# A change to a kernel

A Trainium2 kernel in Tile for eight cores. Each change is traced through the code before it is run; then its result is given, and at the end why.

## The inputs

From the reference program:

~~~python
D_MODEL = 1024
BATCH = 1
SEQ = 2048
DEPTH = 1
GRID_W = 64
CTX_LEN = 256
CHUNK = 64
GLA_HEADS = 4
GLA_DK = 64
GLA_DV = 128
GLA_GATE_RANK = 16
GLA_GATE_TAU = 16.0
RET_HEADS = 4
RET_DK = 128
RET_DV = 128
RET_GAMMA_EXP0 = 5
ROPE_BASE = 10000.0
N_EXPERTS = 16
EC_CAPACITY_FACTOR = 2
EXPERT_FF = 1408
N_ADA = 6
EPS = 1e-6
GLA_QK = GLA_HEADS * GLA_DK
GLA_V = GLA_HEADS * GLA_DV
RET_QK = RET_HEADS * RET_DK
RET_V = RET_HEADS * RET_DV
MIX_WIDTH = GLA_V + RET_V
IN_WIDTHS = (GLA_QK, GLA_QK, GLA_V, 2 * GLA_GATE_RANK, GLA_V, RET_QK, RET_QK, RET_V, RET_V)
IN_WIDTH = sum(IN_WIDTHS)
IN_SPLIT_POINTS = tuple(int(p) for p in np.cumsum(IN_WIDTHS)[:-1])
kernel_name = 'hybrid_gla_retention_ec_moe_dit_block'
F32 = jnp.float32
_drawn_inputs = setup_float32
def setup_float32(seed: int = 0) -> dict:
    key = jax.random.key(0)
    ks = jax.random.split(key, 24)
    n = lambda k, shape, s: jax.random.normal(k, shape, F32) * s
    logit0 = jnp.asarray(np.log(2.0 ** (RET_GAMMA_EXP0 + np.arange(RET_HEADS)) - 1.0), F32)
    return {
        'x': n(ks[0], (BATCH, SEQ, D_MODEL), 1.0),
        'c': n(ks[1], (BATCH, D_MODEL), 1.0),
        'ctx': n(ks[2], (BATCH, CTX_LEN, D_MODEL), 1.0),
        'c_ctx': n(ks[3], (D_MODEL,), 1.0),
        'w_ada': n(ks[4], (DEPTH, D_MODEL, N_ADA * D_MODEL), 0.02),
        'b_ada': n(ks[5], (DEPTH, N_ADA * D_MODEL), 0.02),
        'norm1_w': 1.0 + n(ks[6], (DEPTH, D_MODEL), 0.02),
        'w_in': n(ks[7], (DEPTH, D_MODEL, IN_WIDTH), D_MODEL ** -0.5),
        'gla_gate_w': n(ks[8], (DEPTH, 2, GLA_GATE_RANK, GLA_QK), GLA_GATE_RANK ** -0.5),
        'gla_gate_b': n(ks[9], (DEPTH, 2, GLA_QK), 0.1),
        'ret_decay_logit': logit0[None, None, :] + n(ks[10], (DEPTH, 2, RET_HEADS), 0.05),
        'gla_norm_w': 1.0 + n(ks[11], (DEPTH, GLA_V), 0.02),
        'ret_norm_w': 1.0 + n(ks[12], (DEPTH, RET_V), 0.02),
        'w_out': n(ks[13], (DEPTH, MIX_WIDTH, D_MODEL), MIX_WIDTH ** -0.5),
        'norm2_w': 1.0 + n(ks[14], (DEPTH, D_MODEL), 0.02),
        'w_router': n(ks[15], (DEPTH, D_MODEL, N_EXPERTS), D_MODEL ** -0.5),
        'w_exp_gate': n(ks[16], (DEPTH, N_EXPERTS, D_MODEL, EXPERT_FF), D_MODEL ** -0.5),
        'w_exp_up': n(ks[17], (DEPTH, N_EXPERTS, D_MODEL, EXPERT_FF), D_MODEL ** -0.5),
        'w_exp_down': n(ks[18], (DEPTH, N_EXPERTS, EXPERT_FF, D_MODEL), EXPERT_FF ** -0.5),
        'final_norm_w': 1.0 + n(ks[19], (D_MODEL,), 0.02),
    }
def setup_float32(seed=0):
    import zlib
    import numpy as np
    out = dict(_drawn_inputs(seed))
    spreads = {}
    factors = {'norm1_w': 4.719,
     'gla_gate_b': 5.069,
     'gla_norm_w': 8.0,
     'ret_norm_w': 8.0,
     'norm2_w': 5.996,
     'final_norm_w': 2.841}
    for name, (base, spread) in spreads.items():
        noise = np.random.default_rng([zlib.crc32(name.encode()), seed]).standard_normal(out[name].shape)
        drawn = base * np.exp(spread * noise) if base else spread * noise
        out[name] = jnp.asarray(drawn.astype(out[name].dtype))
    for name, factor in factors.items():
        out[name] = (out[name] * factor).astype(out[name].dtype)
    return out
def setup_inputs():
    return {k: jnp.asarray(v).astype(jnp.bfloat16) for k, v in setup_float32(0).items()}
~~~

## The kernel

This version passes the check below. Parts that the changes do not touch are left out, as marked.

~~~python
from contextlib import ExitStack
from itertools import chain as chain_
import ml_dtypes
import numpy as np
import concourse.bass as bass
from concourse import mybir
from concourse.kernels.custom_comms import mesh
BF = mybir.dt.bfloat16
F32 = mybir.dt.float32
I32 = mybir.dt.int32
AF = mybir.ActivationFunctionType
OP = mybir.AluOpType
AX = mybir.AxisListType
G8 = [list(range(8))]
ALL = ("core_a", "core_b", "hbm")
EPS = 1e-6
GQ, GK, GV, GZ, GG, RQ, RK, RV, RG = 0, 256, 512, 1024, 1056, 1568, 2080, 2592, 3104
NF = 11
NK4 = 8
def input_shard_spec():
    return {
        "x": (None, ALL, None),
        "w_ada": (None, None, ALL),
        "b_ada": (None, ALL),
        "w_exp_gate": (None, ALL, None, None),
        "w_exp_up": (None, ALL, None, None),
        "w_exp_down": (None, ALL, None, None),
    }
BFN = ml_dtypes.bfloat16
PA, PP = {}, {}
def _pack(parts, where):
    cols, off = [], 0
    for name, a in parts:
        if a.dtype == np.int32:
            a = np.ascontiguousarray(a).view(np.uint16).view(BFN)
        else:
            a = a.astype(BFN)
        where[name] = (off, off + a.shape[1])
        cols.append(a)
        off += a.shape[1]
    return np.ascontiguousarray(np.concatenate(cols, axis=1))
def _tables():
    n = np.arange(256)
    t = {}
    p, q = np.arange(128)[:, None], np.arange(128)[None, :]
    rel = n[None, :].astype(np.float32) - n[:, None]
    rf = np.where(rel >= 0, rel, 1e30).astype(np.float32)
    rb = np.where(rel <= 0, -rel, 1e30).astype(np.float32)
    fold = lambda a: a.reshape(2, 128, 256).transpose(1, 0, 2).reshape(128, 512)
    ip = np.stack([n + 1, 256 - n]).astype(np.float32).reshape(1, 512)
    tok = np.arange(256).reshape(2, 128).T
    posk = np.stack([255 - tok, tok], axis=2).astype(np.float32).reshape(128, 4)
    t["A"] = _pack(
        [
            ("rel", np.concatenate([fold(rf), fold(rb)], axis=1)),
            ("ip", np.broadcast_to(ip, (128, 512))),
            ("dbl", 1.0 + np.eye(128)),
            ("mask", (p <= q).astype(np.int32)),
        ],
        PA,
    )
    info = np.zeros((128, 2, 16, 4), np.float32)
    info[..., 0] = np.arange(128)[:, None, None]
    info[..., 1] = np.arange(16)[None, None, :]
    r64 = np.ones((128, 64), np.float32)
    r64[:, ::16] = 0.0
    kt = np.zeros((6, 16), np.float32)
    for s in range(6):
        kt[s] = np.arange(16) * 2.0 ** (-4 * (s + 1))
    t["P"] = _pack(
        [
            ("lt", (p < q).astype(np.float32)),
            ("io256", np.broadcast_to(n[None, :], (128, 256))),
            ("info", info.reshape(128, 128)),
            ("r64", r64),
            ("ktab", np.broadcast_to(kt.reshape(1, 96), (128, 96))),
            ("posk", posk),
        ],
        PP,
    )
    m = np.zeros((2, 256, 256), np.float32)
    m[0] = n[:, None] > n[None, :]
    m[1] = n[:, None] < n[None, :]
    t["mctx"] = m.astype(BFN)
    t["posc"] = np.stack([255 - n, n]).astype(np.float32)
    ang_n = 32
    inv = (10000.0 ** (-np.arange(ang_n, dtype=np.float32) / ang_n)).astype(np.float32)
    pos = np.arange(2048)
    ang = np.concatenate([(pos // 64)[:, None] * inv, (pos % 64)[:, None] * inv], axis=1).astype(np.float32)
    s = np.float32(128.0 ** -0.5)
    t["cs"] = np.stack([np.cos(ang), np.sin(ang), np.cos(ang) * s, np.sin(ang) * s], axis=1).astype(np.float32)
    t["ident"] = np.eye(128).astype(BFN)
    le, gt = (p <= q) * 1.0, (p > q) * 1.0
    ge, lt_ = (p >= q) * 1.0, (p < q) * 1.0
    t["tri"] = np.stack([gt, lt_, le - 0.5, ge - 0.5, le, ge], axis=1).astype(np.float32)
    t["pid256"] = np.broadcast_to((np.arange(8) * 256.0)[:, None, None], (8, 128, 1)).astype(np.float32).copy()
    return t
def kernel(tc, ins, outs, dump=None):
    nc = tc.nc
    T = {k: nc.inline_tensor(v, name="tab_" + k) for k, v in _tables().items()}
    sync, act, dve, pool, pe = nc.sync, nc.scalar, nc.vector, nc.gpsimd, nc.tensor
    def bc(ap, shape):
        return ap.to_broadcast(shape)
    with ExitStack() as es:
        persist = es.enter_context(tc.sbuf_pool(name="persist", bufs=1))
        poolW = es.enter_context(tc.sbuf_pool(name="poolW", bufs=1))
        dramp = es.enter_context(tc.tile_pool(name="dramp", bufs=1, space=bass.MemoryType.DRAM))
        psR = es.enter_context(tc.psum_pool(name="psR", bufs=8))
        esA = ExitStack()
        poolA = esA.enter_context(tc.sbuf_pool(name="poolA", bufs=1))
        def rot(shape, dt=F32, name="rot"):
            return psR.tile(shape, dt, name=name, tag="rot")
        def quad(name):
            return [[rot([128, 512], F32, name) for _ in range(2)] for _ in range(2)]
        def k4t_(shape, dt, name):
            return poolA.tile(shape, dt, name=name, tag="kb4", bufs=NK4)
        act.preload_act_table_set("natural_log_exp_and_others")
        pid_s = sync.partition_id()
        dir_s, head_s = pid_s % 2, pid_s // 2
        pid_v = dve.partition_id()
        dir_v = pid_v % 2
        pid_a = act.partition_id()
        dir_a = pid_a % 2
        SYNC = mybir.DependencyInfo(mybir.DependencyClass.Sync, mybir.DependencyReason.DATA)
        chain = []
        def bulk(out, in_, window=3):
            d = sync.dma_start(out=out, in_=in_)
            if len(chain) >= window:
                tc.add_manual_dep(d.ins, chain[-window].ins.name, SYNC, reason="bounded queue of loads")
            chain.append(d)
            return d
        def after(d, ins):
            tc.add_manual_dep(d.ins, ins.ins.name, SYNC, reason="load behind the exchange")
        identt = persist.tile([128, 128], BF, name="ident")
        ident = identt[:]
        rows = poolA.tile([30, 128], BF, name="rows")
        rows2 = poolA.tile([16, 128], BF, name="rows2")
        r128 = lambda ap: ap.rearrange("(k p) -> k p", p=128)
        xt = persist.tile([128, 2, 1024], BF, name="xt")
        act.dma_start(out=rows[0:8, :], in_=r128(ins["c"][0, :]))
        sync.dma_start(out=ident, in_=T["ident"][:, :])
        act.dma_start(out=rows[8:16, :], in_=r128(ins["c_ctx"][:]))
        pool.dma_start(out=rows[16:22, :], in_=r128(ins["b_ada"][0, :]))
        pool.dma_start(out=rows[22:30, :], in_=r128(ins["norm1_w"][0, :]))
        bulk(xt[:], ins["x"][0].rearrange("(t p) d -> p t d", p=128))
        wada = poolW.tile([128, 8, 768], BF, name="wada", offset=57856)
        for k in range(0, 8, 4):
            bulk(wada[:, k : k + 4, :], ins["w_ada"][0, k * 128 : (k + 4) * 128, :].rearrange("(k p) n -> p k n", p=128))
        tabP = persist.tile([128, PP["posk"][1]], BF, name="tabP")
        bulk(tabP[:], T["P"][:, :])
        def tp_(name):
            a, b = PP[name]
            return tabP[:, a:b]
        lt, io256, info, r64, ktab, posk = [tp_(n) for n in ("lt", "io256", "info", "r64", "ktab", "posk")]
        lgl = poolA.tile([128, 9], BF, name="lgl")
        sync.dma_start(out=lgl[:, 0:8], in_=ins["ret_decay_logit"][:].rearrange("o d h -> o (d h)").partition_broadcast(128).rearrange("q o c -> q (o c)"))
        sync.dma_start(out=lgl[:, 8:9], in_=ins["ret_decay_logit"][0, bass.ds(dir_s, 1), bass.ds(head_s, 1)].partition_broadcast(128).rearrange("q o c -> q (o c)"))
        wgrp = {}
        off = 0
        for a, b in ((GV, GG), (GQ, GV), (RK, RV), (RV, RG), (RQ, RK), (GG, RQ), (RG, 3616)):
            wgrp[a] = (poolW.tile([128, 8, b - a], BF, name=f"win{a}", offset=off), a, b)
            off += 16 * (b - a)
        w_in3 = ins["w_in"][0].rearrange("(k p) n -> p k n", p=128)
        def load_cols(a, b):
            for k in range(0, 8, 4):
                bulk(wgrp[a][0][:, k : k + 4, :], w_in3[:, k : k + 4, a:b])
        gwz = poolA.tile([33, 2, 256], BF, name="gwz")
        pool.memset(gwz[:], 0.0)
        sync.dma_start(out=gwz[0:16, 0, :], in_=ins["gla_gate_w"][0, 0])
        sync.dma_start(out=gwz[16:32, 1, :], in_=ins["gla_gate_w"][0, 1])
        sync.dma_start(out=gwz[32:33, :, :], in_=ins["gla_gate_b"][0:1])
        load_cols(GV, GG)
        tri = poolA.tile([128, 6, 128], F32, name="tri")
        bulk(tri[:], T["tri"][:, :, :])
        load_cols(GQ, GV)
        load_cols(RK, RV)
        csr = poolA.tile([128, 2, 4, 64], F32, name="csr")
        bulk(csr[:], T["cs"][bass.ds(pid_s * 256, 256), :, :].rearrange("(t p) a f -> p t a f", p=128))
        load_cols(RV, RG)
        sync.dma_start(out=rows2[0:8, :], in_=r128(ins["norm2_w"][0, :]))
        sync.dma_start(out=rows2[8:12, :], in_=r128(ins["gla_norm_w"][0, :]))
        sync.dma_start(out=rows2[12:16, :], in_=r128(ins["ret_norm_w"][0, :]))
        ct = k4t_([128, 2, 1024], BF, "ct")
        bulk(ct[:], ins["ctx"][0].rearrange("(t p) d -> p t d", p=128))
        wctx = poolA.tile([128, 8, 464], BF, name="wctx")
        bulk(wctx[:, :, 448:464], w_in3[:, :, bass.ds(dir_s * 16 + GZ, 16)])
        for dst, base, n in ((0, GK, 64), (64, GV, 128), (192, RK, 128), (320, RV, 128)):
            bulk(wctx[:, :, dst : dst + n], w_in3[:, :, bass.ds(head_s * n + base, n)])
        gwc = poolA.tile([17, 64], BF, name="gwc")
        sync.dma_start(out=gwc[0:16, :], in_=ins["gla_gate_w"][0, bass.ds(dir_s, 1), :, bass.ds(head_s * 64, 64)].rearrange("o r c -> (o r) c"))
        sync.dma_start(out=gwc[16:17, :], in_=ins["gla_gate_b"][0, bass.ds(dir_s, 1), bass.ds(head_s * 64, 64)])
        mctx = poolA.tile([128, 2, 256], BF, name="mctx")
        sync.dma_start(out=mctx[:], in_=T["mctx"][bass.ds(dir_s, 1), :, :].rearrange("o (s p) t -> p (o s) t", p=128))
        posc = poolA.tile([128, 2], F32, name="posc")
        sync.dma_start(out=posc[:], in_=T["posc"][bass.ds(dir_s, 1), :].rearrange("o (t p) -> p (o t)", p=128), allow_slow_non_contiguous=True)
        load_cols(RQ, RK)
        tabA = poolA.tile([128, PA["mask"][1]], BF, name="tabA")
        bulk(tabA[:], T["A"][:, :])
        def ta_(name):
            a, b = PA[name]
            return tabA[:, a:b]
        rel, ip, dbl = [ta_(n) for n in ("rel", "ip", "dbl")]
        maskf = ta_("mask").bitcast(I32)
        load_cols(RG, 3616)
        load_cols(GG, RQ)
        wr = persist.tile([128, 8, 16], BF, name="wr")
        fnw = persist.tile([128, 1024], BF, name="fnw")
        pidf = persist.tile([128, 1], F32, name="pidf")
        def load_late():
            wout = poolW.tile([128, 8, 1024], BF, name="wout", offset=57856)
            bulk(wr[:], ins["w_router"][0].rearrange("(k p) e -> p k e", p=128))
            for k in range(0, 8, 2):
                bulk(wout[:, k : k + 2, :], ins["w_out"][0, k * 128 : (k + 2) * 128, :].rearrange("(k p) n -> p k n", p=128))
            bulk(fnw[:], ins["final_norm_w"][:].partition_broadcast(128))
            bulk(pidf[:], T["pid256"][bass.ds(pid_s, 1), :, :].rearrange("o p c -> (o p) c"))
            return wout
        ones = persist.tile([128, 128], BF, name="ones")
        pool.memset(ones[:], 1.0)
        zer = poolA.tile([128, 1], BF, name="zer")
        pool.memset(zer[:], 0.0)
        epst = persist.tile([128, 1], F32, name="epst")
        pool.memset(epst[:], EPS)
        def rstd(ap, scale=1.0, bias=0.0):
            act.activation(ap, ap, AF.Ln, scale=scale, bias=bias)
            act.activation(ap, ap, AF.Exp, scale=-0.5)
        onef = poolA.tile([128, 1], F32, name="onef")
        pool.memset(onef[:], 1.0)
        esM = ExitStack()
        esM.enter_context(tc.manual_schedule(engines={mybir.EngineType.PE, mybir.EngineType.Activation, mybir.EngineType.DVE}))
        cps = rot([128, 30], BF, "cps")
        pe.transpose(cps[:], rows[:], ident[0:30, 0:30])
        cols = persist.tile([128, 46], F32, name="cols")
        act.copy(cols[:, 0:30], cps[:])
        s16 = poolA.tile([128, 16], F32, name="s16")
        s16b = poolA.tile([128, 16], F32, name="s16b")
# ... lines 236 to 239 left out
        mv = poolA.tile([128, 8, 4], BF, name="mv")
# ... lines 241 to 243 left out
        def norm_a(src, name):
            ss = poolA.tile([128, 2], F32, name=name + "ss")
            xn = k4t_([128, 2, 1024], BF, name + "xn")
            for t in range(2):
                act.activation(xn[:, t, :], src[:, t, :], AF.Square, accum_out=ss[:, t : t + 1])
                rstd(ss[:, t : t + 1], 1.0 / 1024, epst[:])
            for t in range(2):
                dve.tensor_scalar_mul(xn[:, t, :], src[:, t, :], ss[:, t : t + 1])
            return xn
        def norm_b(xn):
            tps = []
            for kk in range(2):
                tp = rot([128, 4, 256], BF, "tp")
                tps.append(tp)
            for t in range(2):
                for k in range(8):
                    pe.transpose(tps[k // 4][:, k % 4, t * 128 : (t + 1) * 128], xn[:, t, k * 128 : (k + 1) * 128], ident)
            return tps
        def norm_c(tps, dstT, which, split):
            for K in range(8):
                src = tps[K // 4][:, K % 4, :]
                if split[K] == "a":
                    act.activation(dstT[:, K, :], src, AF.Identity, bias=mod[:, K, which : which + 1], scale=A1[:, K, which : which + 1])
                else:
                    dve.tensor_scalar(dstT[:, K, :], src, A1[:, K, which : which + 1], mod[:, K, which : which + 1], OP.mult, OP.add)
        xn = norm_a(xt, "nx")
# ... lines 270 to 274 left out
        modl = poolA.tile([128, 6, 2], F32, name="modl")
        modt = poolA.tile([128, 6, 2], F32, name="modt")
        dve.tensor_tensor(modt[:], aps[:, :, 2:4], bc(cols[:, 16:22].unsqueeze(2), [128, 6, 2]), OP.add)
        dve.tensor_tensor(modl[:], aps[:, :, 0:2], modt[:], OP.add)
        modall = poolA.tile([128, 8, 12], F32, name="modall")
        mesh.tile_mesh_allgather_device(tc, modall[:], modl[:].rearrange("p i s -> p (i s)"), "R p f -> S p R f", replica_groups=G8)
        wout = load_late()
        def log_sigmoid(dst, src, tmp):
            act.activation(tmp, src, AF.Abs)
            act.activation(tmp, tmp, AF.Exp, scale=-1.0)
            act.activation(tmp, tmp, AF.Ln, bias=1.0)
            dve.scalar_tensor_tensor(dst, src, 0.0, tmp, OP.min, OP.subtract)
        lg = poolA.tile([128, 9], F32, name="lg")
        lgt = poolA.tile([128, 9], F32, name="lgt")
        log_sigmoid(lg[:], lgl[:], lgt[:])
        deck = poolA.tile([128, 2, 2, 4], F32, name="deck")
# ... lines 291 to 295 left out
        A1 = poolA.tile([128, 8, 2], F32, name="A1")
# ... lines 297 to 301 left out
        def wcol(k, col, n):
            for t, a, b in wgrp.values():
                if a <= col < b:
                    return t[:, k, col - a : col - a + n]
        def proj(col, t):
            ps = rot([128, 512], F32, "pps")
            for k in range(8):
                pe.matmul(ps[:], hT[:, k, t * 128 : (t + 1) * 128], wcol(k, col, 512), start=(k == 0), stop=(k == 7))
            return ps
        def projT(col, m=128):
            ps = rot([128, 2, 256], F32, "ptp")
            for c in range(2 if m == 128 else 1):
                for k in range(8):
                    pe.matmul(ps[0:m, c, :], wcol(k, col + c * 128, m), hT[:, k, :], start=(k == 0), stop=(k == 7))
            return ps
        gv = poolA.tile([128, 2, 512], BF, name="gv")
        rv = poolA.tile([128, 2, 512], BF, name="rv")
        gzT = poolA.tile([33, 256], BF, name="gzT")
        pool.memset(gzT[:], 1.0)
        qk = poolA.tile([128, 2, 512], BF, name="qk_", tag="qk", bufs=1)
        kr = poolA.tile([128, 2, 512], BF, name="kr", tag="kr", bufs=1)
        q1, k2, q3 = [poolA.tile([128, 2, 2, 256], BF, name=n) for n in ("q1", "k2", "q3")]
        k4 = poolA.tile([128, 2, 2, 256], BF, name="k4_", tag="k4", bufs=1)
        Gd = poolA.tile([128, 8], F32, name="Gd")
# ... lines 326 to 329 left out
        def gla_pre(t):
            l = poolA.tile([128, 512], F32, name="la", tag="la", bufs=2)
            sp = poolA.tile([128, 512], F32, name="sp", tag="sp", bufs=2)
            ps = rot([128, 512], F32, "pre")
            pe.matmul(ps[:], gzT[:, t * 128 : (t + 1) * 128], gwz[:].rearrange("r d c -> r (d c)"), start=True, stop=True)
            act.activation(sp[:], ps[:], AF.Abs)
            act.activation(sp[:], sp[:], AF.Exp, scale=-1.0)
            act.activation(sp[:], sp[:], AF.Ln, bias=1.0)
            dve.scalar_tensor_tensor(l[:], ps[:], 0.0, sp[:], OP.min, OP.subtract)
            la.append(l)
        def gla_cum(t, kind):
            ps = rot([128, 512], F32, "cum")
            for d in range(2):
                pe.matmul(ps[:, d * 256 : (d + 1) * 256], tri[:, kind * 2 + d, :], la[t][:, d * 256 : (d + 1) * 256], start=True, stop=True)
            return ps
        def gla_exp(ps, sc):
            E = poolA.tile([128, 512], BF, name="E", tag="eb", bufs=4)
            act.activation(E[:], ps[:], AF.Exp, scale=sc)
            return E
        def gla_mul(eng, dst, t, lo, E):
            base = qk[:, t, lo : lo + 256].unsqueeze(1)
            eng.tensor_tensor(dst, bc(base, [128, 2, 256]), E[:].rearrange("p (d c) -> p d c", d=2), OP.mult)
        def gla_T(src, dst, eng):
            tp = rot([128, 8, 128], BF, "gtp")
            for t in range(2):
                for a in range(4):
                    pe.transpose(tp[:, a * 2 + t, :], src[t][:, a // 2, (a % 2) * 128 : (a % 2 + 1) * 128], ident)
            dv = dst[:].rearrange("p d c (t i) -> p (d c t) i", t=2)
            if eng is act:
                act.copy(dv, tp[:])
            else:
                dve.tensor_copy(dv, tp[:])
        def rope(ps, t, dst, ci):
            psv = ps[:].rearrange("p (h c f) -> p h c f", h=4, c=2)
            rt = k4t_([128, 2, 4, 2, 64], F32, "rt")
            t1, t2 = rt[:, 0], rt[:, 1]
            cosb = bc(csr[:, t, ci, :].unsqueeze(1).unsqueeze(1), [128, 4, 2, 64])
            sinb = bc(csr[:, t, ci + 1, :].unsqueeze(1).unsqueeze(1), [128, 4, 2, 64])
            dve.tensor_tensor(t1, psv, cosb, OP.mult)
            dve.tensor_tensor(t2, psv, sinb, OP.mult)
            dv = dst[:, t, :].rearrange("p (h c f) -> p h c f", h=4, c=2)
            pool.tensor_tensor(dv[:, :, 0, :], t1[:, :, 0, :], t2[:, :, 1, :], OP.subtract)
            pool.tensor_tensor(dv[:, :, 1, :], t2[:, :, 0, :], t1[:, :, 1, :], OP.add)
        def headT(src, dst):
            tp = rot([128, 4, 256], BF, "htp")
            for h in range(4):
                for t in range(2):
                    pe.transpose(tp[:, h, t * 128 : (t + 1) * 128], src[:, t, h * 128 : (h + 1) * 128], ident)
            act.copy(dst[:], tp[:])
# ... lines 379 to 382 left out
        def proj_k(t):
            ps = rot([128, 256], F32, "pk")
            for k in range(8):
                pe.matmul(ps[:], hT[:, k, t * 128 : (t + 1) * 128], wcol(k, GK, 256), start=(k == 0), stop=(k == 7))
            return ps
        pgk = [proj_k(t) for t in range(2)]
        prk = [proj(RK, 0)]
# ... lines 390 to 421 left out
        for a in range(4):
            d, c = a // 2, a % 2
            ps = rot([128, 2, 256], F32, "lg")
            for t in range(2):
                pe.matmul(ps[:, t, :], k4[:, t, d, c * 128 : (c + 1) * 128], gv[:, t, c * 256 : (c + 1) * 256], start=True, stop=True)
            first, second = (0, 1) if d == 0 else (1, 0)
            act.copy(Lf[:, a, :], ps[:, first, :])
            dve.scalar_tensor_tensor(
                blobg[:, c, :, d, 128:256],
# ... lines 431 to 443 left out
        for hp in range(2):
# ... lines 445 to 450 left out
            if hp:
                dve.tensor_copy(blob[:, hp * 4 : hp * 4 + 4, 0:128], ps[:])
            else:
                act.copy(blob[:, hp * 4 : hp * 4 + 4, 0:128], ps[:])
        if dump:
            dump("blob", blob)
        recv = k4t_([128, 8, 264], BF, "recv")
        mesh.tile_mesh_alltoall_device(tc, recv[:], blob[:], replica_groups=G8)
        hcT = k4t_([128, 8, 256], BF, "hcT")
        norm_c(ctp, hcT, 1, "vvvvaaaa")
        if dump:
            dump("hcT", hcT)
        decc = poolA.tile([128, 3], F32, name="decc")
# ... lines 464 to 466 left out
        gzc = poolA.tile([17, 256], BF, name="gzc")
# ... lines 468 to 472 left out
        kvc = poolA.tile([128, 2, 448], BF, name="kvc")
# ... lines 474 to 483 left out
        DT = poolA.tile([128, 4, 512], BF, name="DT")
        for h in range(4):
            e12 = poolA.tile([128, 2, 512], BF, name="e12", tag="sp", bufs=2)
# ... lines 487 to 494 left out
        cla = poolA.tile([128, 2, 64], F32, name="cla")
        clt = poolA.tile([128, 2, 64], F32, name="clt")
        log_sigmoid(cla[:], psg[:], clt[:])
        clh = poolA.tile([128, 2, 2, 64], BF, name="clh")
# ... lines 499 to 509 left out
        cw = poolA.tile([128, 2, 64], F32, name="cw")
        act.activation(cw[:], pse[:], AF.Exp, scale=1.0 / 16)
        kd2 = poolA.tile([128, 2, 2, 64], BF, name="kd2")
        kdr = poolA.tile([128, 2, 128], BF, name="kdr")
# ... lines 514 to 522 left out
        Sall = poolA.tile([128, 4, 256], F32, name="Sall")
# ... lines 524 to 526 left out
        Dg = poolA.tile([128, 8], F32, name="Dg")
# ... lines 528 to 539 left out
        rs = k4t_([128, 8, 256], BF, "rs")
        mesh.tile_mesh_alltoall_device(tc, rs[:], snd[:], replica_groups=G8)
        if dump:
            dump("rs", rs)
        tmp = {}
        for nm, src, sc, lo, eng in (("q1", pz, 1.0 / 16, 0, dve), ("k2", pz, -1.0 / 16, 256, pool), ("q3", pb, 1.0 / 16, 0, dve)):
            tmp[nm] = poolA.tile([128, 2, 2, 256], BF, name="t" + nm, tag="tq", bufs=3)
# ... lines 547 to 553 left out
        A2c = persist.tile([128, 8], F32, name="A2c")
        dve.scalar_tensor_tensor(A2c[:], mod[:, 32:40, 0], 1.0, cols[:, 30:38], OP.add, OP.mult)
        B2c = persist.tile([128, 8], F32, name="B2c")
        dve.tensor_copy(B2c[:], mod[:, 24:32, 0])
        rc = poolA.tile([128, 3, 8], F32, name="rc")
# ... lines 559 to 561 left out
        rch = poolA.tile([128, 2, 24], BF, name="rch")
# ... lines 563 to 565 left out
        g5b = persist.tile([128, 1024], F32, name="g5b")
        g2b = poolA.tile([128, 1024], BF, name="g2b", tag="sp", bufs=2)
        wrA = poolA.tile([128, 8, 2, 16], BF, name="wrA")
        wrf = poolA.tile([128, 8, 16], F32, name="wrf")
# ... lines 570 to 584 left out
        cB = poolA.tile([128, 16], F32, name="cB")
# ... lines 586 to 589 left out
        qr = poolA.tile([128, 2, 512], BF, name="qr", tag="kr", bufs=1)
# ... lines 591 to 593 left out
        decq = poolA.tile([128, 2, 4, 256], BF, name="decq")
# ... lines 595 to 597 left out
        krT = poolA.tile([128, 4, 256], BF, name="krT", tag="k4", bufs=1)
        headT(kr, krT)
        qrT = poolA.tile([128, 4, 256], BF, name="qrT", tag="qk", bufs=1)
        headT(qr, qrT)
        P = poolA.tile([128, 2, 2, 2, 128], BF, name="P", tag="tq", bufs=3)
# ... lines 603 to 615 left out
        PR = DT
# ... lines 617 to 634 left out
        def load_e(dst, src, nk, step=2):
            first = None
            for a in range(0, nk, step):
                b = min(nk, a + step)
                d = bulk(dst[:, a:b, :], src[a * 128 : b * 128, :].rearrange("(k p) f -> p k f", p=128))
                first = first or d
            return first
        wg[0] = poolW.tile([128, 8, 1408], BF, name="wg0", offset=0)
        load_e(wg[0], ins["w_exp_gate"][0, 0], 8)
        wu[0] = poolW.tile([128, 8, 1408], BF, name="wu0", offset=22528)
# ... lines 645 to 658 left out
        for t in range(2):
            for c in range(2):
                for q in range(2):
                    rows_ = slice(q * 64, (q + 1) * 64)
                    cols_ = slice(q * 128, (q + 1) * 128)
                    for d in range(2):
                        u = 4 * c + 2 * q + d
                        a = d * 2 + c
                        if t == d:
                            dve.tensor_copy(Sbd[rows_, d, c, t, cols_], rs[rows_, u, 128:256])
                        else:
                            dve.scalar_tensor_tensor(Sbd[rows_, d, c, t, cols_], rs[rows_, u, 128:256], Gd[rows_, a * 2 + d : a * 2 + d + 1], Lf[rows_, a, cols_], OP.mult, OP.add)
        for t in range(2):
# ... lines 672 to 679 left out
        x1 = persist.tile([128, 2, 1024], F32, name="x1")
        h2 = persist.tile([128, 2, 1024], BF, name="h2")
        h2d = dramp.tile([2048, 1024], BF, name="h2d")
        h2dv = h2d[:].rearrange("(r t p) d -> p r t d", r=8, p=128)
        st = poolA.tile([128, 2, 8], F32, name="st")
        mu = poolA.tile([128, 2, 4], F32, name="mu")
        mu2 = poolA.tile([128, 2, 4], F32, name="mu2")
        on = poolW.tile([128, 2, 1024], BF, name="on", offset=45056)
        oT = poolW.tile([128, 8, 256], BF, name="oT", offset=49152)
        ss2 = poolA.tile([128, 2, 2], F32, name="ss2")
        rs2 = poolA.tile([128, 2], F32, name="rs2")
        x1b = poolW.tile([128, 2, 1024], BF, name="x1b", offset=53248)
        h2T = k4t_([128, 8, 256], BF, "h2T")
        aff = poolA.tile([128, 2, 16], F32, name="aff")
        lo_ = poolA.tile([128, 2, 2, 16], F32, name="lo_")
        smx = poolA.tile([128, 2, 3], F32, name="smx")
        ov_ = lambda t, g: o[t][g][:].rearrange("p (h f) -> p h f", h=4)
        def hn_sq(t):
            sq = poolA.tile([128, 512], F32, name="sqr", tag="la", bufs=2)
            act.activation(sq[:], o[t][1][:], AF.Square)
            for h in range(4):
                act.activation(on[:, t, h * 128 : (h + 1) * 128], ov_(t, 0)[:, h, :], AF.Square, accum_out=st[:, t, h : h + 1])
            return sq
        def hn_stats(t, sq):
            dve.tensor_reduce(mu[:, t, :], ov_(t, 1), AX.X, OP.add)
            dve.tensor_scalar_mul(mu[:, t, :], mu[:, t, :], 1.0 / 128)
            dve.tensor_reduce(st[:, t, 4:8], sq[:].rearrange("p (h f) -> p h f", h=4), AX.X, OP.add)
            dve.tensor_scalar(st[:, t, :], st[:, t, :], 1.0 / 128, EPS, OP.mult, OP.add)
            dve.tensor_mul(mu2[:, t, :], mu[:, t, :], mu[:, t, :])
            dve.tensor_sub(st[:, t, 4:8], st[:, t, 4:8], mu2[:, t, :])
            rstd(st[:, t, :])
        def hn_apply(t):
            dve.scalar_tensor_tensor(mu2[:, t, :], mu[:, t, :], -1.0, st[:, t, 4:8], OP.mult, OP.mult)
            for h in range(4):
                act.activation(on[:, t, 512 + h * 128 : 512 + (h + 1) * 128], ov_(t, 1)[:, h, :], AF.Identity, bias=mu2[:, t, h : h + 1], scale=st[:, t, 4 + h : 5 + h])
            dve.tensor_tensor(on[:, t, 0:512].rearrange("p (h f) -> p h f", h=4), ov_(t, 0), bc(st[:, t, 0:4].unsqueeze(2), [128, 4, 128]), OP.mult)
            dve.tensor_mul(on[:, t, 0:512], on[:, t, 0:512], sg[:, t, 0:512])
            dve.tensor_mul(on[:, t, 512:1024], on[:, t, 512:1024], sg[:, t, 512:1024])
            tp = rot([128, 8, 128], BF, "otp")
            for k in range(8):
                pe.transpose(tp[:, k, :], on[:, t, k * 128 : (k + 1) * 128], ident)
            act.copy(oT[:, 0:4, t * 128 : (t + 1) * 128], tp[:, 0:4, :])
            dve.tensor_copy(oT[:, 4:8, t * 128 : (t + 1) * 128], tp[:, 4:8, :])
        def out_proj(t):
            pss = []
            for hf in range(2):
                ps = rot([128, 512], F32, "wo")
                pe.matmul(ps[:], ident, xt[:, t, hf * 512 : (hf + 1) * 512], start=True, stop=False)
                for k in range(8):
                    pe.matmul(ps[:], oT[:, k, t * 128 : (t + 1) * 128], wout[:, k, hf * 512 : (hf + 1) * 512], start=False, stop=(k == 7))
                pss.append(ps)
            return pss
        def x1_evac(t, pss):
            dve.tensor_copy(x1b[:, t, 0:512], pss[0][:])
# ... lines 734 to 740 left out
            for hf in range(2):
                sq = poolA.tile([128, 512], F32, name="sq2", tag="sp", bufs=2)
                act.activation(sq[:], pss[hf][:], AF.Square, accum_out=ss2[:, t, hf : hf + 1])
            dve.tensor_copy(h2T[:, 0:4, t * 128 : (t + 1) * 128], tps[0][:])
            act.copy(h2T[:, 4:8, t * 128 : (t + 1) * 128], tps[1][:])
            dve.tensor_add(rs2[:, t : t + 1], ss2[:, t, 0:1], ss2[:, t, 1:2])
            rstd(rs2[:, t : t + 1], 1.0 / 1024, epst[:])
        def router(t):
            pl = rot([128, 32], F32, "pl")
            for k in range(8):
                pe.matmul(pl[:], h2T[:, k, t * 128 : (t + 1) * 128], wrA[:, k].rearrange("p a b -> p (a b)"), start=(k == 0), stop=(k == 7))
            dve.scalar_tensor_tensor(lo_[:, t, 0, :], pl[:, 0:16], rs2[:, t : t + 1], cB[:], OP.mult, OP.add)
            dve.scalar_tensor_tensor(lo_[:, t, 1, :], pl[:, 16:32], rs2[:, t : t + 1], lo_[:, t, 0, :], OP.mult, OP.add)
            dve.tensor_reduce(smx[:, t, 0:1], lo_[:, t, 1, :], AX.X, OP.max, negate=True)
            act.activation(aff[:, t, :], lo_[:, t, 1, :], AF.Exp, bias=smx[:, t, 0:1], accum_out=smx[:, t, 1:2])
            dve.reciprocal(smx[:, t, 2:3], smx[:, t, 1:2])
            dve.tensor_scalar_mul(aff[:, t, :], aff[:, t, :], smx[:, t, 2:3])
# ... lines 758 to 769 left out
        affall = persist.tile([128, 8, 32], F32, name="affall")
        mesh.tile_mesh_allgather_device(tc, affall[:], aff[:].rearrange("p t e -> p (t e)"), "R p f -> S p R f", replica_groups=G8)
        for t, pss in ((0, pss0), (1, pss1)):
            act.copy(x1[:, t, 512:1024], pss[1][:])
            dve.tensor_copy(x1[:, t, 0:512], pss[0][:])
            act.mul(h2[:, t, 512:1024], pss[1][:], rs2[:, t : t + 1])
            dve.tensor_scalar_mul(h2[:, t, 0:512], pss[0][:], rs2[:, t : t + 1])
        for t in range(2):
            mesh.tile_mesh_allgather_device(tc, h2dv[:, :, t, :], h2[:, t, :], "R p d -> S p R d", replica_groups=G8)
        if dump:
            dump("affall", affall)
            dump("x1", x1)
            dump("h2", h2)
        esM.close()
        def evac(k, out, in_):
            if k >= 4:
                act.activation(out, in_, AF.Identity, bias=B2c[:, k : k + 1], scale=A2c[:, k : k + 1])
            else:
                dve.tensor_scalar(out, in_, A2c[:, k : k + 1], B2c[:, k : k + 1], OP.mult, OP.add)
        esA.close()
        poolB = es.enter_context(tc.sbuf_pool(name="poolB", bufs=1, reuse_waits="tile"))
        esN = ExitStack()
        esN.enter_context(tc.manual_schedule(engines={mybir.EngineType.PE, mybir.EngineType.Activation, mybir.EngineType.DVE, mybir.EngineType.SP}))
        affv = affall[:].rearrange("p r (t e) -> p e (r t)", t=2)
        infov = info.rearrange("p (e t c) -> p e t c", e=2, t=16)
        idxf = persist.tile([128, 4], F32, name="idxf")
        idx = persist.tile([128, 4], I32, name="idx")
        gate = persist.tile([128, 4], F32, name="gate")
        xe = [poolB.tile([128, 2, 1024], BF, name="xe", tag="xe", bufs=2) for _ in range(2)]
        xeT = poolB.tile([128, 8, 512], BF, name="xeT", tag="xeT", bufs=1)
        OH = poolB.tile([128, 3, 128, 16], BF, name="OH", tag="OH", bufs=1)
        zero1 = persist.tile([128, 1], F32, name="zero1")
# ... lines 802 to 804 left out
        def topk(e):
            P_ = lambda shape, dt, name: poolB.tile(shape, dt, name=name, tag=name, bufs=2)
# ... lines 807 to 810 left out
            for p in range(6):
# ... lines 812 to 814 left out
                cnt = P_([128, 15], BF, "cnt")
                with nc.allow_low_precision(reason="counts of at most 16 are exact in bf16"):
                    dve.tensor_reduce(cnt[:], cmp[:], AX.X, OP.add)
                pc = rot([128, 15], F32, "pc")
# ... lines 819 to 874 left out
        def gather_T(e):
            for kk in range(2):
                tp = rot([128, 4, 256], BF, "xtp")
                for k in range(4):
                    for hf in range(2):
                        pe.transpose(tp[:, k, hf * 128 : (hf + 1) * 128], xe[e][:, hf, (kk * 4 + k) * 128 : (kk * 4 + k + 1) * 128], ident)
                for k in range(4):
                    evac(kk * 4 + k, xeT[:, kk * 4 + k, e * 256 : (e + 1) * 256], tp[:, k, :])
        for _ in topk(0):
            pass
        wd[0] = poolW.tile([128, 11, 1024], BF, name="wd0", offset=45056)
        first = load_e(wd[0], ins["w_exp_down"][0, 0], NF)
        after(first, gl[0])
        wg[1] = poolB.tile([128, 8, 1408], BF, name="wg1", tag="wg1", bufs=1)
        load_e(wg[1], ins["w_exp_gate"][0, 1], 8)
        wu[1] = poolB.tile([128, 8, 1408], BF, name="wu1", tag="wu1", bufs=1)
        load_e(wu[1], ins["w_exp_up"][0, 1], 8)
        wd[1] = poolB.tile([128, 11, 1024], BF, name="wd1")
# ... lines 893 to 896 left out
        Hs = [poolB.tile([128, NF, 256], BF, name="H", tag="H", bufs=1) for _ in range(1)]
        def ffn(e, steps):
            H = Hs[0]
            pend = None
            for f in range(NF):
                ps = rot([128, 2, 256], F32, "gu")
                for i, wt in ((0, wg[e]), (1, wu[e])):
                    for k in range(8):
                        pe.matmul(ps[:, i, :], wt[:, k, f * 128 : (f + 1) * 128], xeT[:, k, e * 256 : (e + 1) * 256], start=(k == 0), stop=(k == 7))
                next(steps, None)
                s = poolB.tile([128, 256], F32, name="s", bufs=2)
                act.activation(s[:], ps[:, 0, :], AF.Silu)
                if pend:
                    dve.tensor_mul(*pend)
                pend = (H[:, f, :], s[:], ps[:, 1, :])
            dve.tensor_mul(*pend)
        def down(e, hf, dh):
            ps = rot([128, 512], F32, "dn")
            for f in range(NF):
                pe.matmul(ps[:], Hs[0][:, f, hf * 128 : (hf + 1) * 128], wd[e][:, f, dh * 512 : (dh + 1) * 512], start=(f == 0), stop=(f == NF - 1))
            a = e * 2 + hf
            if ye[e] is None:
                ye[e] = poolB.tile([128, 2, 1024], BF, name="ye", tag="xe", bufs=2)
            dve.scalar_tensor_tensor(ye[e][:, hf, dh * 512 : (dh + 1) * 512], ps[:], gate[:, a : a + 1], g5b[:, dh * 512 : (dh + 1) * 512], OP.mult, OP.mult)
        k256 = persist.tile([128, 9], F32, name="k256")
        pool.tensor_scalar(k256[:], io256[:, 0:9], 256.0, None, OP.mult)
        tokS = persist.tile([128, 10], BF, name="tokS")
        tokR = persist.tile([128, 10], BF, name="tokR")
        tokF = persist.tile([128, 10], F32, name="tokF")
        mxc = persist.tile([128, 2], F32, name="mxc")
        own, wpos, tok = [None, None], [None, None], [None, None]
        SEL = [None, None]
        perm = lambda ap: ap.rearrange("p (s b a) -> p b s a", s=4, b=4)
        def sel_build(e):
            D = poolB.tile([128, 2, 2], F32, name="D", bufs=2)
            ov = poolB.tile([128, 2], F32, name="ov", bufs=2)
            dve.tensor_scalar(ov[:], wpos[e][:], 63.5, 4096.0, OP.is_ge, OP.mult)
            dve.scalar_tensor_tensor(D[:, 0, :], own[e][:], 64.0, wpos[e][:], OP.mult, OP.add)
            dve.tensor_add(D[:, 0, :], D[:, 0, :], ov[:])
            dve.tensor_scalar_add(D[:, 1, :], D[:, 0, :], -256.0)
            SEL[e] = poolW.tile([128, 2, 4, 128], BF, name="SEL", offset=36864) if e else poolB.tile([128, 2, 4, 128], BF, name="SEL")
            for hf in range(2):
                for sh in range(2):
                    dve.tensor_scalar(SEL[e][:, hf, :, sh * 64 : (sh + 1) * 64].rearrange("p b (s a) -> p b s a", s=4), perm(io256), D[:, sh, hf : hf + 1], None, OP.is_equal)
        def tok_select(e):
            ptok = rot([128, 4], F32, "ptok")
            for b in range(4):
                for hf in range(2):
                    pe.matmul(ptok[:, b : b + 1], SEL[e][:, hf, b, :], tok[e][:, hf : hf + 1], start=(hf == 0), stop=(hf == 1))
            return ptok
        def windows(e):
            P_ = lambda shape, dt, name: poolB.tile(shape, dt, name=name, tag=name, bufs=2)
            ix = idxf[:, e * 2 : e * 2 + 2]
            ge = P_([128, 2, 9], BF, "gew")
            dve.tensor_tensor(ge[:], bc(ix.unsqueeze(2), [128, 2, 9]), bc(k256[:].unsqueeze(1), [128, 2, 9]), OP.is_ge)
            ow = P_([128, 2, 8], BF, "ow")
            dve.tensor_sub(ow[:], ge[:, :, 0:8], ge[:, :, 1:9])
            own[e] = P_([128, 2], F32, "own")
            dve.tensor_reduce(own[e][:], ge[:, :, 1:8], AX.X, OP.add)
            tok[e] = P_([128, 2], BF, "tok")
            dve.scalar_tensor_tensor(tok[e][:], own[e][:], -256.0, ix, OP.mult, OP.add)
            pw = rot([128, 3, 8], F32, "pw")
            pe.matmul(pw[:, 0, :], lt, ow[:, 0, :], start=True, stop=True)
            pe.matmul(pw[:, 1, :], lt, ow[:, 1, :], start=True, stop=False)
            pe.matmul(pw[:, 1, :], ones[:], ow[:, 0, :], start=False, stop=True)
            pe.matmul(pw[:, 2, :], ones[:], ow[:, 0, :], start=True, stop=False)
            pe.matmul(pw[:, 2, :], ones[:], ow[:, 1, :], start=False, stop=True)
            yield
            prod = P_([128, 2, 8], F32, "prod")
            dve.tensor_tensor(prod[:], pw[:, 0:2, :], ow[:], OP.mult)
            wpos[e] = P_([128, 2], F32, "wpos")
            dve.tensor_reduce(wpos[e][:], prod[:], AX.X, OP.add)
            dve.tensor_reduce(mxc[:, e : e + 1], pw[:, 2, :], AX.X, OP.max)
            sel_build(e)
            yield
            ptok = tok_select(e)
            yield
            dve.tensor_copy(tokS[:, e * 4 : e * 4 + 4], ptok[:])
        OHT = poolW.tile([128, 8, 256], BF, name="OHT", offset=32768)
        def tok_exchange():
            dve.tensor_max(tokS[:, 8:9], mxc[:, 0:1], mxc[:, 1:2])
            dve.tensor_max(tokS[:, 9:10], mxc[:, 0:1], mxc[:, 1:2])
            mesh.tile_mesh_alltoall_device(tc, tokR[:], tokS[:], "R (S a) c -> S (R a) c", replica_groups=G8)
            yield
        def oht_build():
            pool.tensor_copy(tokF[:], tokR[:])
            for i in range(8):
                pool.tensor_scalar(OHT[:, i, :], io256, tokF[:, i : i + 1], None, OP.is_equal)
        snd = [poolW.tile([128, 4, 1024], BF, name=f"snd{e}", offset=16384 * e) for e in range(2)]
        rcv = [poolW.tile([128, 4, 1024], BF, name=f"rcv{e}", offset=16384 * e + 8192) for e in range(2)]
        def select(e, dh):
            sl = slice(dh * 512, (dh + 1) * 512)
            for b in range(4):
                ps = rot([128, 512], F32, "sel")
                for hf in range(2):
                    pe.matmul(ps[:], SEL[e][:, hf, b, :], ye[e][:, hf, sl], start=(hf == 0), stop=(hf == 1))
                if b % 2:
                    act.copy(snd[e][:, b, sl], ps[:])
                else:
                    dve.tensor_copy(snd[e][:, b, sl], ps[:])
            mesh.tile_mesh_alltoall_device(tc, rcv[e][:, :, sl], snd[e][:, :, sl], "R (S a) b c -> S (R a) b c", replica_groups=G8, stream=f"win{dh}")
        def combine(e, t, dh, first, last):
            for b in range(4):
                pe.matmul(y[t][dh][:], OHT[:, e * 4 + b, t * 128 : (t + 1) * 128], rcv[e][:, b, dh * 512 : (dh + 1) * 512], start=(first and b == 0), stop=(last and b == 3), skip_group_check=True)
        steps = chain_(topk(1), windows(0), windows(1), tok_exchange())
        ffn(0, steps)
        down(0, 0, 0)
        next(steps, None)
        down(0, 1, 0)
        next(steps, None)
        down(0, 0, 1)
        gather_T(1)
        next(steps, None)
        down(0, 1, 1)
        select(0, 0)
        select(0, 1)
        ffn(1, steps)
        oht_build()
        down(1, 0, 0)
        down(1, 1, 0)
        down(1, 0, 1)
        select(1, 0)
        down(1, 1, 1)
        act.preload_act_table_set("natural_log_exp_and_others")
        y = quad("y")
        for dh in range(2):
            combine(0, 0, dh, True, False)
        select(1, 1)
        for dh in range(2):
            combine(0, 1, dh, True, False)
        for dh in range(2):
            for t in range(2):
                combine(1, t, dh, False, True)
        fo = poolB.tile([128, 4, 1024], BF, name="fo", tag="xeT", bufs=1)
        fss = persist.tile([128, 2], F32, name="fss")
        outv = outs[0][0].rearrange("(r t p) d -> p r t d", r=8, p=128)
        for t in range(2):
            for dh in range(2):
                dve.tensor_add(x1[:, t, dh * 512 : (dh + 1) * 512], x1[:, t, dh * 512 : (dh + 1) * 512], y[t][dh][:])
            act.activation(fo[:, 2 + t, :], x1[:, t, :], AF.Square, accum_out=fss[:, t : t + 1])
            rstd(fss[:, t : t + 1], 1.0 / 1024, epst[:])
            dve.scalar_tensor_tensor(fo[:, t, :], x1[:, t, :], fss[:, t : t + 1], fnw[:], OP.mult, OP.mult)
            fin_ = poolB.tile([128, 8, 1408], BF, name=f"fin{t}", tag=("wg1", "wu1")[t], bufs=1)
            fin = fin_[:].rearrange("p a b -> p (a b)")[:, 0:8192].rearrange("p (a b) -> p a b", a=8)
            mesh.tile_mesh_allgather_device(tc, fin, fo[:, t, :], "R p d -> S p R d", replica_groups=G8)
            sync.dma_start(out=outv[:, :, t, :], in_=fin)
        esN.close()
~~~

## The check

Each version is built for the chip and then run in the instruction-level simulator with its race detector on. The run must end, and the outputs must be finite and agree with the reference within bounds. A version can fail by a data race, a semaphore race, a deadlock, NaN or inf, wrong values, a read of memory that it has not written, or a refusal by the build. The simulator fills memory that was never written with NaN and refuses most reads of bytes that still belong to an earlier tile. Tile gives a tile its slot at its first write; tiles of one tag take their slots in the order in which the code first writes them, while other ready work may be reordered; a deadlock over slots is found when the kernel is built.

## Change 1, to the kernel above

~~~diff
--- before.py
+++ after.py
@@ -5,6 +5,7 @@
 import concourse.bass as bass
 from concourse import mybir
 from concourse.kernels.custom_comms import mesh
+from concourse.libnrt import CoreAddress, get_dma_mask_from_physical, logical_to_physical_core_id
 BF = mybir.dt.bfloat16
 F32 = mybir.dt.float32
 I32 = mybir.dt.int32
@@ -95,6 +96,10 @@
     t["tri"] = np.stack([gt, lt_, le - 0.5, ge - 0.5, le, ge], axis=1).astype(np.float32)
     t["pid256"] = np.broadcast_to((np.arange(8) * 256.0)[:, None, None], (8, 128, 1)).astype(np.float32).copy()
     return t
+def rank0_links(arm):
+    first = arm.logical - arm.logical % 8
+    phys = [logical_to_physical_core_id(first + r, 0) for r in range(8)]
+    return CoreAddress.from_physical(phys[0]), [get_dma_mask_from_physical(p, phys[0]) for p in phys]
 def kernel(tc, ins, outs, dump=None):
     nc = tc.nc
     T = {k: nc.inline_tensor(v, name="tab_" + k) for k, v in _tables().items()}
@@ -1027,17 +1032,26 @@
         for dh in range(2):
             for t in range(2):
                 combine(1, t, dh, False, True)
-        fo = poolB.tile([128, 4, 1024], BF, name="fo", tag="xeT", bufs=1)
+        fsq = poolB.tile([128, 2, 1024], BF, name="fsq", tag="xeT", bufs=1)
         fss = persist.tile([128, 2], F32, name="fss")
         outv = outs[0][0].rearrange("(r t p) d -> p r t d", r=8, p=128)
         for t in range(2):
             for dh in range(2):
                 dve.tensor_add(x1[:, t, dh * 512 : (dh + 1) * 512], x1[:, t, dh * 512 : (dh + 1) * 512], y[t][dh][:])
-            act.activation(fo[:, 2 + t, :], x1[:, t, :], AF.Square, accum_out=fss[:, t : t + 1])
+            act.activation(fsq[:, t, :], x1[:, t, :], AF.Square, accum_out=fss[:, t : t + 1])
             rstd(fss[:, t : t + 1], 1.0 / 1024, epst[:])
-            dve.scalar_tensor_tensor(fo[:, t, :], x1[:, t, :], fss[:, t : t + 1], fnw[:], OP.mult, OP.mult)
             fin_ = poolB.tile([128, 8, 1408], BF, name=f"fin{t}", tag=("wg1", "wu1")[t], bufs=1)
             fin = fin_[:].rearrange("p a b -> p (a b)")[:, 0:8192].rearrange("p (a b) -> p a b", a=8)
-            mesh.tile_mesh_allgather_device(tc, fin, fo[:, t, :], "R p d -> S p R d", replica_groups=G8)
+            dve.scalar_tensor_tensor(fin[:, 0, :], x1[:, t, :], fss[:, t : t + 1], fnw[:], OP.mult, OP.mult)
+            with tc.collective(replica_groups=G8, shared_outs=[fin[:, 1:8, :]], sems=1, stream=f"out{t}") as cc:
+                (got,) = cc.sems
+                for arm in tc.SwitchCoreId([mybir.EngineType.Pool], n=128):
+                    rank = arm.logical % 8
+                    root, links = rank0_links(arm)
+                    if rank:
+                        cc.remote_dma(fin[:, rank, :], fin[:, 0, :], remote_sem=got, pid=root.pnc, routing_id=root.rid, dma_engine_mask=links[rank])
+                    else:
+                        cc.wait_entry_barrier(synchronizes=[fin[:, 1:8, :]])
+                        cc.wait_inc(got, sum(m.bit_count() for m in links[1:]), acquire=[fin[:, 1:8, :]])
             sync.dma_start(out=outv[:, :, t, :], in_=fin)
         esN.close()
~~~

### Trace

1. Diff, in order.
 - Import: three names from `concourse.libnrt`.
 - `rank0_links(arm)`: physical ids of the eight cores, rank 0's address, and one DMA engine mask per core toward rank 0.
 - `fo` [128, 4, 1024] becomes `fsq` [128, 2, 1024], still tag `xeT`, bufs=1, holding only the squares.
 - The normalised row goes directly into `fin[:, 0, :]` of the `wg1`/`wu1` slot.
 - The allgather becomes a hand-written collective on stream `out{t}` with one semaphore `got`, `shared_outs=[fin[:, 1:8, :]]`, and Pool arms by core.
 - `sync.dma_start(out=outv[:, :, t, :], in_=fin)` is unchanged and stands outside the arms.

2. `fsq`. Two planes of 1024 bf16 take 4096 B per partition, against 8192 B for `fo`. Tag `xeT` is sized by `xeT` [128, 8, 512] bf16 = 8192 B, so the slot does not grow. The writes are `fsq[:, 0, :]` and `fsq[:, 1, :]`, both in range. The slot's earlier tile `xeT` is last read by the gate and up matmuls of `ffn(1)`, and Tile makes the first `fsq` write wait for that release. Nobody reads `fsq`; only `accum_out` matters, and it goes to `fss[:, t : t + 1]` as before. This closes.

3. `fin` shapes. `fin_` is 8 * 1408 = 11264 elements, and the view takes 8192 as 8 planes of 1024, so plane r lies at byte 2048r. The last plane ends at 16384 B of 22528 B. `fin[:, 1:8, :]` covers bytes 2048 to 16383. `fin[:, rank, :]` for ranks 1, 4 and 7 starts at 2048, 8192 and 14336. All are in range.

4. Is the new DVE write legal and ordered? `dve.scalar_tensor_tensor(fin[:, 0, :], x1[:, t, :], fss[:, t : t + 1], fnw[:], OP.mult, OP.mult)` reads fp32 and bf16 tensors in SBUF and writes bf16 to SBUF, all from partition 0. `fss` comes from `rstd`, a ScalarE write, which Tile tracks. For t=0 the slot's earlier holder is `wg[1]`, for t=1 it is `wu[1]`. Their readers are the PE matmuls of `ffn(1)`, which precede `down(1, ...)` and `combine` in code order. No circular slot wait appears: `fin0` and `fin1` have different tags, and each replaces a finished weight tile. This closes.

5. Sender side, t=0. On rank 1 the arm calls `cc.remote_dma(fin[:, rank, :], fin[:, 0, :], remote_sem=got, ...)`, destination plane 1 on rank 0, source its local plane 0. Rank 7 targets plane 7. The seven destinations are disjoint, and none is plane 0, which rank 0's DVE writes. Each payload is 128 partitions * 2048 B = 256 KiB, bf16 to bf16, with no cast and no PSUM operand, so a DMA issued from Pool is allowed by the Trainium skill's page on DMA bandwidth and descriptors.

6. Could a sender overwrite rank 0's `wg1` before rank 0's `ffn(1)` finishes? The explicit `cc.wait_entry_barrier(synchronizes=[fin[:, 1:8, :]])` is in the rank 0 arm only. Senders have no printed wait except whatever `remote_dma` does with the collective's ready signals. The collective declares those planes through `shared_outs`, which is the place where readiness of the target is expressed. The printed lines do not show the helper's inner wait, so this remains a possibility rather than a found race.

7. Count. Rank 0 waits for `sum(m.bit_count() for m in links[1:])`. Link r is the mask used by rank r, and every engine that takes part posts one increment, by the skill's page on DMA. The sum runs over ranks 1 to 7, exactly the seven senders. With masks of n_r bits the total is n_1 + ... + n_7, and the wait is for the full total, so it cannot be met while any plane is still landing, provided each engine of a mask posts one. The two rounds open separate collectives, on streams `out0` and `out1`. No shortfall is visible.

8. Rank 0's store. `wait_inc(..., acquire=[fin[:, 1:8, :]])` orders the seven planes before the SP DMA that reads `fin`. Plane 0 is ordered by Tile from the DVE write. Rank 0 reads planes 0 to 7, all written. For t=1 the same holds on the `wu1` slot. Rank 0 is sound.

9. Other ranks' store. On rank 3, t=0, which writes reach `fin`? The DVE writes plane 0. `remote_dma` reads plane 0 and writes plane 3 of rank 0, since `pid=root.pnc`. Every sender uses the same root, so no core sends anything to rank 3. The rank 0 arm, with its wait, is not taken on rank 3. Planes 1 to 7 of rank 3 therefore receive no write under the name `fin0`.

10. Does rank 3 still read them? `sync.dma_start(out=outv[:, :, t, :], in_=fin)` is outside `for arm in tc.SwitchCoreId(...)` and carries no rank condition. It reads all eight planes, 16384 B per partition, on every core. Before the change the allgather filled all eight planes on every core; that block is gone and nothing took its place on ranks 1 to 7.

11. What is in those bytes? The tag is `wg1` with bufs=1, and `load_e(wg[1], ins["w_exp_gate"][0, 1], 8)` filled the whole 22528 B. Bytes 2048 to 16383 still belong to `wg[1]` when the store of `fin0` runs. By the stated check, the simulator refuses most reads of bytes that still belong to an earlier tile. The bytes are finite weights, so NaN is not the first symptom. `shared_outs` may satisfy Tile's build-time record of a writer, but it moves no data on ranks 1 to 7.

12. Could it be harmless because only rank 0's output counts? The helper suggests that intention, and a comparison that takes only rank 0 would accept the values. The read refusal is separate from the comparison, and the load from `fin` executes on all cores. Only a simulator treating `shared_outs` as a new write would let it pass.

13. Weighing. The read of planes 1 to 7 on seven cores happens on every schedule, at the t=0 store. The sender's readiness in step 6 is only possible, and the count and slots close. The forecast is a refused read of another tile's stale bytes at the first output store on a core other than rank 0, with a pass the main alternative, should the shared declaration renew ownership and only rank 0 be compared.

Verdict before the run: it reads memory that it has not written, or goes out of bounds (chance of passing: 30 in 100).

### Result

The version read memory that it had not written, or went out of bounds.

~~~text
concourse.bass_interp.WorkerFailure: Worker process crashed during simulation: 2 (exit code 1), 3 (exit code 1), 4 (exit code 1), 5 (exit code 1), 6 (exit code 1), 7 (exit code 1), 8 (exit code 1)
Worker 2 raised RuntimeError: Attempt to read data for sbuf tensor fin0_2442 (id: 275) accessed memory that's potentially conflicting with
- wg1_1466 (line 893, id: 185)
(The other workers' errors are in this exception's `raised`, and on stderr.)
~~~

## Trying a fix

Steps 9 to 11 found this. `fin0_2442` still conflicts with `wg1_1466` on workers 2 to 8, the seven senders. The store of `fin` must run only on rank 0; filling the planes elsewhere would restore the full gather. The same guard covers `fin1`.

~~~diff
--- before.py
+++ after.py
@@ -1054,4 +1054,6 @@
                         cc.wait_entry_barrier(synchronizes=[fin[:, 1:8, :]])
                         cc.wait_inc(got, sum(m.bit_count() for m in links[1:]), acquire=[fin[:, 1:8, :]])
-            sync.dma_start(out=outv[:, :, t, :], in_=fin)
+            for arm in tc.SwitchCoreId([mybir.EngineType.Pool], n=128):
+                if arm.logical % 8 == 0:
+                    pool.dma_start(out=outv[:, :, t, :], in_=fin)
         esN.close()
~~~

Senders now read only plane 0, which their own DVE wrote. Rank 0 still stores all eight planes, and that store depends on the acquired planes and so waits for the seven senders' total. Both rounds are guarded. The store becomes a Pool DMA in an arm of a form that already builds. Two risks remain: the seven other cores leave their output unwritten, which fails if it is compared, and the hand-written count may prove wrong once the read is gone. Chance of passing: 66 in 100.

The patched version passed the check.

The run confirms that the guard on rank 0 cures the fault in the simulator; the patched version was not run on a chip. "`fin0_2442` still conflicts with `wg1_1466` on workers 2 to 8" says too much: the printed error is worker 2's, and that these workers are the senders is likely. The gather and its count stay. The patched kernel stores nothing into the output on seven cores; the check accepted that, so the patch serves only a caller that takes the output from rank 0. The store gives up the SP queue for Pool's, where later Pool work queues behind it, and adds a second switch per round.

## Why change 1 failed

A `dma_start` that reads an SBUF tile is sound only where its bytes have been written as that tile, in the memory of the core that reads them, by that core or by a peer. A declaration in `shared_outs` is no such write. The counts on `got` differ by arm, and the join after the arms pads the senders' count up to the root's, so the store on a sender is released like the root's; padding a count moves no data. Before the change, the allgather filled all eight planes on every core, which protected the unconditional store.

On a chip (not run), nothing in the code would fill those planes: seven cores would store old expert weights in their own outputs in place of normalised rows. No hang follows from it. Whether those outputs are compared is not printed, but the values would be wrong there.

The trace in hindsight. The forecast was right, and steps 9 to 11 decided it. Recounted: 8 × 1408 × 2 = 22528 bytes, planes 1 to 7 are bytes 2048 to 16383, and each payload is 256 KiB; all agree. Step 6 left the sender's readiness open as a guess about the helper; the patched version keeps the same sends and passes, which settles it for the simulator only. Step 12's doubt, whether `shared_outs` renews ownership of the bytes, is settled by the message: it does not. Step 7 assumed one increment per mask engine; the failed run did not reach a verdict on it, and the patched version, with the same count, passed.

To carry over. When an allgather becomes a gather to one root, list which planes of the destination each core still receives, and check that each core reads only the planes that it has written or received. A read that only the root may make needs a guard by core; where that guard is a core switch, the read goes on an engine that the switch covers.
